# A change to a kernel

A Trainium2 kernel in raw Bass. Each change is traced through the code before it is run; then its result is given, and at the end why.

## The inputs

From the reference program:

~~~python
D_MODEL = 1024
BATCH = 1
SEQ = 256
DEPTH = 2
GRID_W = 64
CTX_LEN = 256
EPS = 1e-6
ROPE_THETA = 10000.0
Q_BLOCK = 128
D_MIX = D_MODEL
DA_HEADS = 4
DA_QK = 32
DA_V = 2 * DA_QK
DA_WIDTH = DA_HEADS * DA_V
DA_IN = 2 * DA_HEADS * 2 * DA_QK + DA_HEADS * DA_V
SSD_HEADS = 8
SSD_P = 64
SSD_INNER = SSD_HEADS * SSD_P
SSD_GROUPS = 2
SSD_STATE = 64
SSD_CONV = 3
SSD_CHUNK = 128
SSD_CONV_DIM = SSD_INNER + 2 * SSD_GROUPS * SSD_STATE
SSD_IN = SSD_INNER + SSD_CONV_DIM + 2 * SSD_HEADS
MLA_HEADS = 4
MLA_Q_RANK = 256
MLA_KV_RANK = 128
MLA_NOPE = 64
MLA_ROPE = 32
MLA_V = 64
MLA_WIDTH = MLA_HEADS * MLA_V
MLA_IN = MLA_Q_RANK + MLA_KV_RANK + MLA_ROPE
MLA_SCALE = (MLA_NOPE + MLA_ROPE) ** -0.5
IN_WIDTH = DA_IN + SSD_IN + MLA_IN
N_EXPERTS = 16
N_GROUPS = 4
TOP_K = 2
D_EXPERT = 512
kernel_name = 'hybrid_dit_diffattn_ssd_mla_moe'
~~~

The reference program's inputs, by name, type and shape:

~~~text
x: float32 [1, 256, 1024]
c: float32 [1, 1024]
ctx: float32 [1, 256, 1024]
c_ctx: float32 [1024]
norm_mix_g: float32 [2, 1024]
norm_ffn_g: float32 [2, 1024]
w_mod: float32 [2, 1024, 6144]
b_mod: float32 [2, 6144]
w_in: float32 [2, 1024, 2480]
w_out: float32 [2, 1024, 1024]
da_lambda: float32 [2, 4, 32]
da_subln_g: float32 [2, 64]
ssd_conv_w: float32 [2, 3, 768]
ssd_conv_b: float32 [2, 768]
ssd_dt_bias: float32 [2, 2, 8]
ssd_a_log: float32 [2, 2, 8]
ssd_d: float32 [2, 8]
ssd_norm_g: float32 [2, 512]
mla_q_norm_g: float32 [2, 256]
mla_kv_norm_g: float32 [2, 128]
mla_w_uq: float32 [2, 256, 384]
mla_w_ukv: float32 [2, 128, 512]
router_w: float32 [1024, 16]
router_bias: float32 [16]
exp_w_gate: float32 [2, 16, 1024, 512]
exp_w_up: float32 [2, 16, 1024, 512]
exp_w_down: float32 [2, 16, 512, 1024]
final_norm_g: float32 [1024]
~~~

## The kernel

This version passes the check below. Parts that the changes do not touch are left out, as marked.

~~~python
import math
from contextlib import ExitStack
import numpy as np
import concourse.bass as bass
from concourse import mybir
ALU = mybir.AluOpType
ACT = mybir.ActivationFunctionType
F32 = mybir.dt.float32
I32 = mybir.dt.int32
BF16 = mybir.dt.bfloat16
AX = mybir.AxisListType
P = 128
DM = 1024
KT = DM // P
NCTX, NLAT = 256, 256
T = NCTX + NLAT
TT = T // P
DEPTH = 2
GRID_W = 64
EPS = 1e-6
DA_H, DA_QK, DA_V = 4, 32, 64
SSD_H, SSD_P, SSD_N, SSD_INNER = 8, 64, 64, 512
# ... lines 23 to 27 left out
NE, NG, DE = 16, 4, 512
DA_SCALE = DA_QK ** -0.5
MLA_SCALE = HD ** -0.5
V_BMOD, V_GMIX, V_GFFN, V_CONVW, V_CONVB, V_QG, V_KVG, V_SSDG, V_SUBG, V_FING, NVEC = (
# ... lines 32 to 38 left out
SLOT = 4096
HALF = DM // 2
BLOCK = 64
# ... lines 42 to 44 left out
PAIRS = 3
ROWS = 6144
ZERO_DMAS = 4
# ... lines 48 to 53 stand in the diff
def shape_constants():
    c = np.zeros((P, NCONST), np.float32)
    i = np.arange(P)
# ... lines 57 to 59 left out
    half = DA_QK // 2
# ... lines 61 to 126 left out
def hybrid_dit_kernel(nc, consts, x, c, ctx, c_ctx, norm_mix_g, norm_ffn_g, w_mod, b_mod, w_in, w_out, da_lambda,
# ... lines 128 to 130 left out
    with ExitStack() as stack:
        def sb(name, *shape, dtype=F32):
            return stack.enter_context(nc.sbuf_tensor(name, list(shape), dtype))
        sems = {}
        def S(name, layer=None):
            key = name if layer is None else f"{name}_{layer}"
            if key not in sems:
                sems[key] = stack.enter_context(nc.semaphore(key))
            return sems[key]
        FIRST_T = [0, 2]
# ... lines 141 to 143 left out
        ones = sb("ones", P, P)
        ones_mean = sb("ones_mean", P, P)
# ... lines 146 to 152 left out
        mod = sb("mod", P, DEPTH, 48, 2)
        gain = sb("gain", P, DEPTH, 2, KT, 2)
        wuq = sb("wuq", P, 2, DA_H * HD)
        wukv = sb("wukv", P, 512)
        rw = sb("rw", P, KT, NE)
        rstd = sb("rstd", P, T)
        small = sb("small", P, 64)
        rt = sb("rt", P, 12, TT, NE)
# ... lines 161 to 167 left out
        arena = sb("arena", P, 21760)
        at = [0]
        def take(n, where=None):
            a = at[0] if where is None else where
            if where is None:
                at[0] += n
            return arena[:, a:a + n]
# ... lines 175 to 193 left out
        y_sums = [y_acc, rstd[:, :]]
# ... lines 195 to 221 left out
        late_at = 2 * SLOT
        y_tok2 = take(TT * DM, SLOT).rearrange("p (t n) -> p t n", n=DM)
# ... lines 224 to 229 stand in the diff
        slots = nc.dram_tensor("slots", (ROWS, DM), F32, kind="Internal").ap()
        ps = stack.enter_context(nc.psum_tensor("ps", [P, 8, 512], F32))
        chunks = []
        for g in range(3):
            chunks += [("mod", 0, g, k) for k in range(4)]
            if g == 0:
                chunks += [("in", 0, n, 0) for n in ("x", "bcv", "dtm", "qk", "z")]
        chunks += [("mod", 1, g, k) for g in range(3) for k in range(4)]
        chunks += [("out", 0, n, 0) for n in range(2)]
        after = [("in", 1, n, 0) for n in ("x", "bcv", "dtm", "qk", "z")] + [("out", 1, n, 0) for n in range(2)]
# ... lines 240 to 258 left out
        def first_column(layer, name, m):
            return P * FIRST_T[layer] if (name, m) in (("xbc", 5), ("lat", 0), ("lat", 1)) else 0
        def squares_of(name):
            return squares if name.endswith("ffn") else u
        NORMS = ["0mix", "0ffn", "1mix", "1ffn", "final"]
        eights = {n: 8 * i for i, n in enumerate(NORMS)}
        squares_base = dict(zip(NORMS, (0, 8, 16, 16 + TT - FIRST_T[0], 24 + TT - FIRST_T[0])))
# ... lines 266 to 272 stand in the diff
            return int(layer == 0 and 2 <= s < 2 + MODS_LEFT)
        def tiles_before(layer):
            return (TT - FIRST_T[0]) * layer
# ... lines 276 to 296 left out
        n_vec_dmas, n_bcast_dmas = len(vec_loads), len(bcast_loads) + 1
        block = stack.enter_context(nc.Block())
        @block.tensor
        def _(pe):
# ... lines 301 to 304 left out
            def open_bank(name):
                i = len(entry)
                entry[name] = i
                if i >= 2:
                    pe.wait_ge(evacuated, i - 1)
                return ps[:, i % 2, :]
            def close_bank(last):
                last.then_inc(filled, 1)
            def read_back(name):
                pe.wait_ge(evacuated, entry[name] + 1)
            def tr(dst, src):
                n = src.shape[0]
                return nc.tensor.transpose(dst, src, ident[0:n, 0:n])
            def modulation(part):
# ... lines 319 to 327 left out
                if kk == 0 and group:
                    pe.wait_ge(S("mod_placed"), group)
                w = wait_chunk(("mod", l, g, kk)).rearrange("p (k n) -> p k n", k=2)
                for k2 in range(2):
                    k = 2 * kk + k2
                    for j in range(4):
                        last = nc.tensor.matmul(bank[32 * j:32 * j + 32, :], cond[:, k, :],
                                                w[:, k2, 512 * j:512 * j + 512], start=(k == 0), stop=(k == 7),
                                                tile_position=(0, 32 * j))
# ... lines 337 to 350 left out
            def norm_mean(name, c0):
                pe.wait_ge(S("squares_summed"), NORMS.index(name) + 1)
                bank = open_bank(f"ms{name}")
                close_bank(nc.tensor.matmul(bank[:, 0:T - c0], ones_mean[:, :], rstd[:, c0:T], start=True, stop=True))
            def feature_major(name, w, n, c0, ready=None, width=P, row=0):
                bank = open_bank(name)
                for k in range(KT):
                    if ready is not None:
                        pe.wait_ge(S("u_ready"), ready + 2 * (k + 1))
# ... lines 360 to 486 left out
            def scan_tiles(l):
# ... lines 488 to 511 left out
                for i, t in enumerate(tiles):
# ... lines 513 to 516 left out
                    for d in range(2):
                        pe.wait_ge(S("xdt_ready"), 2 * tiles_before(l) + 2 * i + d + 1)
                        pe.wait_ge(S("w_ready", l), 2 * i + d + 1)
                        for hh in range(SSD_H):
                            last = nc.tensor.matmul(ps[:, 4, 64 * hh:64 * hh + 64], ews[i % 2][d][:, hh, :],
                                                    xdt_of(i, d)[:, 64 * hh:64 * hh + 64], start=(d == 0 and hh == 0),
                                                    stop=(d == 1 and hh == 7), skip_group_check=True)
                        for g in range(2):
# ... lines 525 to 531 stand in the diff
                    if i + 2 < len(tiles):
                        scores(i + 2)
                        cast_rows(i + 2, 0)
                        spare(SCAN_MODS[2])
# ... lines 536 to 542 stand in the diff
                close_bank(last)
            def attention(l):
                units = attention_units(l)
                before, groups_before = units0 * l, units0 // DA_H * l
                pe.wait_ge(S("roped"), l + 1)
                for s in range(len(units) - DA_H + LAG_TURN + 1):
# ... lines 549 to 554 left out
                    if s < len(units):
# ... lines 556 to 558 left out
                        pair = 2 + 2 * (s % 2)
# ... lines 560 to 571 left out
                    if 0 <= n < len(units):
# ... lines 573 to 577 left out
                        if n >= 1 and units[n - 1][3] == NCTX:
                            pe.wait_ge(S("probs_t_ready"), before + n)
                            if nk > NCTX:
                                pe.wait_ge(S("mod_placed"), DEPTH * DEPTH_GROUPS)
# ... lines 582 to 587 left out
                    if 0 <= n < len(units):
# ... lines 589 to 594 left out
                        for k in range(nk // P):
                            last = nc.tensor.matmul(ps[:, g % 2, 64 * hh:64 * hh + 64], probs_t[:, n % 2, k, :],
# ... lines 597 to 600 left out
                    if g is not None:
                        pe.wait_ge(S("o_ready"), groups_before + g + 1)
                        for m in range(2):
                            last = tr(ps[:, g % 2, 256 + P * m:256 + P * m + P],
                                      o_sb[:, units[DA_H * g][0] == "ml", P * m:P * m + P])
# ... lines 606 to 611 stand in the diff
                    for m in range(4):
                        name = f"mix{l}{4 * n + m}"
                        bank = open_bank(name)
                        for k in range(KT):
# ... lines 616 to 643 stand in the diff
                pe.wait_ge(S("chosen_ready"), l + 1)
                bank = open_bank(f"places{l}")
                chosen = chosen_bf
                for t in tiles:
                    for t2 in range(FIRST_T[l], t):
                        nc.tensor.matmul(bank[:, NE * t:NE * t + NE], ones_bf, chosen[:, t2, :],
                                         start=(t2 == FIRST_T[l]), stop=False)
                    nc.tensor.matmul(bank[:, NE * t:NE * t + NE], tri_bf, chosen[:, t, :],
# ... lines 652 to 656 left out
            def experts(l):
# ... lines 658 to 661 left out
                with pe.Fori(0, n_more + 1) as p:
# ... lines 663 to 670 left out
                    def gate_up(b):
# ... lines 672 to 674 left out
                        pair = pairs_gu[o % PAIRS]
                        for k in range(KT):
                            x_k = x_t[:, b % 2, k % 4, BLOCK * (k // 4):BLOCK * (k // 4) + BLOCK]
                            for half in range(2):
                                a = DE * k + 256 * half
                                last = nc.tensor.matmul(
                                    ps[BLOCK * half:BLOCK * half + BLOCK, 2 + b % 2, :].rearrange("p (s n) -> p s n", s=2),
                                    x_k, pair[:, :, a:a + 256], start=(k == 0), stop=(k == KT - 1),
                                    tile_position=(0, BLOCK * half))
# ... lines 684 to 689 left out
                    def project_down(b):
# ... lines 691 to 695 left out
                        for f in range(4):
                            for half in range(2):
                                last = nc.tensor.matmul(
# ... lines 699 to 701 left out
                                    tile_position=(0, BLOCK * half))
# ... lines 703 to 724 left out
            for l in range(DEPTH):
                pe.sem_inc(S("gu_done", l), len(expert_blocks(l)))
                pe.sem_inc(S("down_done", l), len(expert_blocks(l)))
# ... lines 728 to 750 left out
            for l in range(DEPTH):
# ... lines 752 to 764 left out
                rotate(l)
                scan_tiles(l)
# ... lines 767 to 772 stand in the diff
                places(l)
                experts(l)
                add_experts(l)
            norm_mean("final", NCTX)
            for t in (2, 3):
                for half in range(2):
                    bank = open_bank(f"out{t}{half}")
                    for m in range(4):
                        k = 4 * half + m
                        pe.wait_ge(S("u_ready"), ready_base["final"] + k + 1)
# ... lines 783 to 785 left out
        def _(dve):
            step = Tally(S("vector_step"))
            read = Tally(evacuated)
            def link(ins):
                dve.wait_ge(step.sem, step.by(ins))
            def claim(name):
                assert read.n == entry[name], (name, read.n, entry[name])
                dve.wait_ge(filled, read.n + 1)
                return ps[:, read.n % 2, :]
            def emptied(ins):
                read.by(ins)
# ... lines 797 to 799 left out
            tt, ts, stt = v.tensor_tensor, v.tensor_scalar, v.scalar_tensor_tensor
            def modulation(part):
                l, g, kk = part
                group = DEPTH_GROUPS * l + g
                if kk == 3:
                    dve.wait_ge(S("mod_chunk_used"), 4 * group + 4)
                    v.tensor_copy(modrow[:, :], ps[:, MOD_BANK, :]).then_inc(S("modrow_ready"), 1)
# ... lines 807 to 809 left out
                tt(mod[:, l, 16 * g:16 * g + 16, :].rearrange("p (j s) c -> p j s c", s=4),
                   ps[:, MOD_BANK, :].rearrange("p (s j r) -> p j s r", s=4, j=4)[:, :, :, 0:2],
                   vec[:, l, 16 * g:16 * g + 16].rearrange("p (j s) -> p j s", s=4).unsqueeze(3)
                   .to_broadcast([P, 4, 4, 2]), ALU.add).then_inc(S("mod_placed"), 1)
                dve.wait_ge(S("mod_placed"), group + 1)
                if g != 1:
                    n, at_v = (0, V_GMIX) if g == 0 else (1, V_GFFN)
                    scale = mod[:, l, 8:16, :] if g == 0 else mod[:, l, 32:40, :]
                    stt(gain[:, l, n, :, :], scale, 1.0,
                        vec[:, l, at_v:at_v + KT].unsqueeze(2).to_broadcast([P, KT, 2]), ALU.add,
                        ALU.mult).then_inc(S("gain_ready"), 1)
# ... lines 821 to 825 left out
            def add_square(name, c0, k):
# ... lines 827 to 830 left out
                ins = tt(rstd[:, c0:T], sq[:, 0, c0:T] if k == 1 else rstd[:, c0:T], sq[:, k, c0:T], ALU.add)
                if k < KT - 1:
                    link(ins)
# ... lines 834 to 845 stand in the diff
            def project(l):
                first = FIRST_T[l]
                for m in range(6):
                    c0 = first_column(l, "xbc", m)
                    bank = claim(f"xbc{l}{m}")[:, 0:T - c0].rearrange("p (s t) -> p s t", t=NCTX)
                    acc = xbc[:, m, c0:T].rearrange("p (s t) -> p s t", t=NCTX)
# ... lines 852 to 854 left out
                    emptied(stt(acc[:, :, 0:255], bank[:, :, 1:256], w[:, 2:3], acc[:, :, 0:255], ALU.mult, ALU.add))
# ... lines 856 to 864 left out
            def take_steps(l):
                if l == 0:
                    dve.wait_ge(S("bcast_landed"), 16 * n_bcast_dmas)
# ... lines 868 to 904 left out
            def rotate(l):
# ... lines 906 to 916 left out
                v.tensor_copy(km[NOPE:HD, 1:4, :], km[NOPE:HD, 0:1, :].to_broadcast([ROPE, 3, T])).then_inc(
# ... lines 918 to 920 left out
            def steps_one(l):
                dve.wait_ge(S("dt_exp"), 2 * l + 1)
                ts(sc[:, 3, :], sc[:, 2, :], 1.0, None, ALU.add).then_inc(S("dt_u"), 1)
# ... lines 924 to 949 left out
            def scan_states(l):
# ... lines 951 to 969 left out
                dve.sem_inc(S("states_done"), 1)
            def scan_tiles(l):
# ... lines 972 to 993 left out
                for i, t in enumerate(tiles):
                    if i:
# ... lines 996 to 1002 stand in the diff
                                  ps[:, 5:7, 256 * d:256 * d + 256].rearrange("p g (h n) -> p g h n", h=4),
                                  sc[:, 3, 32 * d + 8 * t:32 * d + 8 * t + 8].rearrange("p (g h) -> p g h", g=2)
                                  .unsqueeze(3).to_broadcast([P, 2, 4, SSD_P]), ALU.mult)
                    link(last)
                    link(tt(y_sum, y_sum, y_two, ALU.add))
                    tt(y_sum, y_sum, ps[:, 4, :], ALU.add).then_inc(S("y_banks_read", l), 1)
                    dve.wait_ge(S("y_banks_read", l), i + 1)
# ... lines 1010 to 1016 stand in the diff
                        masked_scores(i + 2)
                        clamp(i + 2, 0)
                        spare(SCAN_MODS[2])
                    if i:
                        y_turned(l, t - 1)
# ... lines 1022 to 1030 stand in the diff
                    last = ts(u[:, 2 + m, P * t:P * t + P], bank[:, P * m:P * m + P],
                              vec[:, l, V_SSDG + m:V_SSDG + m + 1], None, ALU.mult)
                emptied(last)
            def lam(l):
                lv = bcast[:, l, B_LAM:B_LAM + 128].rearrange("p (a b n) -> p a b n", a=2, b=2)
                link(tt(o_sq[:, 0:64].rearrange("p (a n) -> p a n", a=2), lv[:, :, 0, :], lv[:, :, 1, :], ALU.mult))
                v.tensor_reduce(small[:, 4:6], o_sq[:, 0:64].rearrange("p (a n) -> p a n", a=2), AX.X,
                                ALU.add).then_inc(S("lam_sums"), 1)
                dve.wait_ge(S("lam_exp"), l + 1)
                link(tt(small[:, 8:9], small[:, 7:8], small[:, 6:7], ALU.subtract))
                link(ts(small[:, 8:9], small[:, 8:9], lam_init(l), None, ALU.subtract))
            def attention(l):
# ... lines 1043 to 1045 left out
                for s in range(len(units) - DA_H + LAG_PLACE + 1):
                    if s == 2:
                        y_turned(l, TT - 1)
                    if s < len(units):
                        kind, t, hh, nk = units[s]
                        nm = 2 if kind == "da" else 1
                        pair = 2 + 2 * (s % 2)
# ... lines 1053 to 1073 left out
            def take_out(l, g):
# ... lines 1075 to 1081 left out
                else:
# ... lines 1083 to 1085 left out
                    v.tensor_reduce(small[:, 12:16], sq, AX.X, ALU.add).then_inc(S("o_squared"), 1)
            def norm_out(l, g):
                kind, t, _, _ = attention_units(l)[DA_H * g]
                if kind == "da":
                    ob = o_sb[:, 0, :].rearrange("p (h n) -> p h n", n=DA_V)
                    dve.wait_ge(S("o_rstd"), units0 // 8 * l + t - FIRST_T[l] + 1)
                    tt(ob, ob, small[:, 12:16].unsqueeze(2).to_broadcast([P, DA_H, DA_V]),
                       ALU.mult).then_inc(S("o_ready"), 1)
            def place_out(l, g):
                kind, t, _, _ = attention_units(l)[DA_H * g]
                dve.wait_ge(S("o_turned"), units0 // DA_H * l + g + 1)
                bank = ps[:, g % 2, 256:512].rearrange("p (m n) -> p m n", n=P)
                if kind == "da":
                    ts(u[:, 0:2, P * t:P * t + P], bank, vec[:, l, V_SUBG:V_SUBG + 1], 1.0 - lam_init(l), ALU.mult,
# ... lines 1100 to 1108 stand in the diff
                        last = stt(h[:, m, a:a + NCTX], bank[:, a - c0:a - c0 + NCTX],
                                   mod[:, l, V_GATE_MIX + m, s:s + 1], h[:, m, a:a + NCTX], ALU.mult, ALU.add)
                    emptied(last)
                    if m:
                        add_square(f"{l}ffn", c0, m - 1)
                add_square(f"{l}ffn", c0, KT - 1)
            def add_experts(l, norm_name):
                tiles = range(FIRST_T[l], TT)
                def add_squares(i):
                    dve.wait_ge(S("squares"), squares_base[norm_name] + i + 1)
                    cols = slice(P * tiles[i], P * tiles[i] + P)
                    ins = v.tensor_reduce(rstd[:, cols], u[:, :, cols].rearrange("p k t -> p t k"), AX.X, ALU.add)
                    if i == len(tiles) - 1:
                        ins.then_inc(S("squares_summed"), 1)
# ... lines 1123 to 1129 left out
                for i, t in enumerate(tiles):
                    if i + 1 < len(tiles):
                        combine(i + 1)
                    for half in range(2):
# ... lines 1134 to 1139 left out
                        emptied(last)
# ... lines 1141 to 1143 left out
            def router(l):
                f = FIRST_T[l]
                lg, aff, sel, pair, w1, w2, w3, oh1, oh2, sm, key, msk = (rt[:, s, f:TT, :] for s in range(12))
                n = TT - f
                def g4(ap):
# ... lines 1149 to 1157 stand in the diff
                link(tt(sel, aff, bcast[:, l, B_RB:B_RB + NE].unsqueeze(1).to_broadcast([P, n, NE]), ALU.add))
# ... lines 1159 to 1169 stand in the diff
                link(v.tensor_reduce(gs, pr, AX.X, ALU.max))
                link(v.tensor_reduce(gb, gs, AX.X, ALU.max))
                link(tt(gk, gs, gb.to_broadcast([P, n, 4]), ALU.is_equal))
# ... lines 1173 to 1181 stand in the diff
                for oh in (oh1, oh2):
                    link(v.tensor_reduce(w3[:, :, 0:1], sm, AX.X, ALU.max))
                    link(tt(key, sm, w3[:, :, 0:1].to_broadcast([P, n, NE]), ALU.is_equal))
                    link(tt(key, key, cst[:, C_PE:C_PE + NE].unsqueeze(1).to_broadcast([P, n, NE]), ALU.mult))
                    link(v.tensor_reduce(w3[:, :, 0:1], key, AX.X, ALU.max))
                    link(tt(oh, key, w3[:, :, 0:1].to_broadcast([P, n, NE]), ALU.is_equal))
# ... lines 1188 to 1196 left out
                count = bank[:, NE * TT:NE * TT + NE]
# ... lines 1198 to 1208 left out
                ts(slot_ids[:, f:TT, :], slot_sum[:, f:TT, :], -1.0, None, ALU.add).then_inc(S("slots_ready"), 1)
# ... lines 1210 to 1222 left out
                v.tensor_copy(passes[:, l:l + 1], small[:, 25:26]).then_inc(S("passes_ready"), 1)
# ... lines 1224 to 1227 left out
            def experts(l):
                nb = len(expert_blocks(l))
                dve.sem_inc(S("y_ready", l), 2)
                for k in range(2):
                    dve.sem_inc(S(f"y_stored{k}", l), 32)
                dve.wait_ge(S("passes_ready"), l + 1)
                n_more = v.value_load(passes[0:1, l:l + 1], min_val=0, max_val=TT - 1)
                with dve.Fori(0, n_more + 1) as p:
# ... lines 1236 to 1240 left out
                    def take_y(b):
                        dve.wait_ge(S("down_done", l), p * nb + (nb + b + 1))
                        dve.wait_ge(S(f"y_stored{b % 2}", l), p * (16 * nb) + 32 * (b // 2 + 1))
                        v.tensor_copy(y_sb[:, b % 2, :], ps[:, 6 + b % 2, :]).then_inc(S("y_ready", l), 1)
# ... lines 1245 to 1250 left out
            v.memset(ones[:, :], 1.0).then_inc(S("ones_ready"), 1)
            v.memset(ones_mean[:, :], 1.0 / DM).then_inc(S("ones_ready"), 1)
# ... lines 1253 to 1261 left out
            dve.sem_inc(S("cond_ready"), 1)
# ... lines 1263 to 1304 left out
        def _(act):
            a = nc.scalar.activation
            step = Tally(S("scalar_step"))
            def link(ins):
                act.wait_ge(step.sem, step.by(ins))
            def wait_evac(name):
                act.wait_ge(evacuated, entry[name] + 1)
            def exp_and_ln():
                nc.scalar.preload_act_table_set("natural_log_exp_and_others")
            def rsqrt(dst, src, sem, scale=1.0, bias=0.0):
                link(a(dst, src, ACT.Ln, scale=scale, bias=bias))
                a(dst, dst, ACT.Exp, scale=-0.5).then_inc(sem, 1)
            def norm(name, c0, source, gains, shifts):
                if name in ("1mix", "final"):
                    for t in range(TT if name == "1mix" else NLAT // P):
                        t = t if name == "1mix" else NCTX // P + t
                        wait_evac(f"{source}{t}1")
                        cols = slice(P * t, P * t + P)
                        a(u[:, :, cols], h[:, :, cols], ACT.Square).then_inc(S("squares"), 1)
# ... lines 1324 to 1331 stand in the diff
                    act.wait_ge(S("u_scaled"), eights[name] + k + 1)
                    if gains is None:
                        a(u[:, k, c0:T], u[:, k, c0:T], ACT.Identity,
                          scale=vec[:, 0, V_FING + k:V_FING + k + 1]).then_inc(S("u_ready"), 1)
                    else:
                        for s in range(c0 // NCTX, 2):
                            cols = u[:, k, NCTX * s:NCTX * s + NCTX]
                            a(cols, cols, ACT.Identity, scale=gains[1][:, k, s:s + 1],
                              bias=shifts[:, k, s:s + 1]).then_inc(S("u_ready"), 1)
            def project(l):
                for m in range(6):
                    act.wait_ge(filled, entry[f"xbc{l}{m}"] + 1)
                    c0 = first_column(l, "xbc", m)
                    a(xbc[:, m, c0:T], ps[:, entry[f"xbc{l}{m}"] % 2, 0:T - c0], ACT.Identity,
                      scale=vec[:, l, V_CONVW + 6 + m:V_CONVW + 7 + m],
# ... lines 1347 to 1362 left out
            def steps(l):
                act.wait_ge(S("dt_abs"), l + 1)
                a(sc[:, 2, :], sc[:, 1, :], ACT.Exp, scale=-1.0).then_inc(S("dt_exp"), 1)
# ... lines 1366 to 1368 left out
            def scan(l):
# ... lines 1370 to 1372 left out
                a(sc[:, 5, :], sc[:, 10, :], ACT.Exp).then_inc(S("decays_ready"), 1)
# ... lines 1374 to 1377 left out
                def decays(i, d):
                    act.wait_ge(S("decay_clamped", l), 2 * i + d + 1)
                    a(ews[i % 2][d], ews[i % 2][d], ACT.Exp).then_inc(S("decay_exp", l), 1)
                decays(0, 0)
                decays(0, 1)
                decays(1, 0)
# ... lines 1384 to 1392 stand in the diff
                units = attention_units(l)
                mx, nb, rs, rr = (stats[:, s] for s in range(4))
                act.wait_ge(S("lam_sums"), l + 1)
                a(small[:, 6:8], small[:, 4:6], ACT.Exp).then_inc(S("lam_exp"), 1)
                for s in range(len(units) - DA_H + LAG_OUT + 1):
                    if s < len(units):
# ... lines 1399 to 1403 left out
                        for m in range(nm):
                            last = a(probs[:, s % 3, m, 0:nk], ps[:, 2 + 2 * (s % 2) + m, 0:nk], ACT.Exp,
                                     scale=DA_SCALE if kind == "da" else MLA_SCALE, bias=nb[:, s, m:m + 1],
# ... lines 1407 to 1409 left out
                    if 0 <= n < len(units):
# ... lines 1411 to 1414 left out
                        nc.scalar.copy(probs_t[:, n % 2, 0:nk // P, :],
# ... lines 1416 to 1418 left out
                    if g is not None and units[DA_H * g][0] == "da":
                        t = units[DA_H * g][1]
                        act.wait_ge(S("o_squared"), units0 // 8 * l + t - FIRST_T[l] + 1)
# ... lines 1422 to 1435 stand in the diff
                nb = len(blocks)
                act.sem_inc(S("x_turned", l), X_BUFFERS)
# ... lines 1438 to 1440 left out
                with act.Fori(0, n_more + 1) as p:
# ... lines 1442 to 1450 left out
                    def copy_x(b):
                        act.wait_ge(S("x_turned", l), p * nb + (X_BUFFERS + b + 1))
                        act.wait_ge(S("gu_done", l), p * nb + (nb + b - 1))
                        nc.scalar.copy(x_t[:, b % 2, :, :], ps[:, 4, :].rearrange("p (j s) -> p j s", s=P)).then_inc(
                            S("x_t_ready", l), 1)
                    def silu(b):
                        act.wait_ge(S("gu_done", l), p * nb + (nb + b + 1))
                        a(silu_g, ps[:, 2 + b % 2, 0:256], ACT.Silu).then_inc(S("silu_done", l), 1)
                    def copy_hidden(b):
                        act.wait_ge(S("hid_turned", l), p * nb + (b + 1))
                        nc.scalar.copy(hid_t, ps[:, 5, 0:256].rearrange("p (j s) -> p j s", s=P)).then_inc(
# ... lines 1462 to 1489 left out
                act.sem_inc(S("all_stored", l), 1)
                exp_and_ln()
                act.wait_ge(S("gates_ready"), l + 1)
                for t in range(f, TT):
                    act.wait_ge(S(f"y_back{t}", l), 32)
                    a(y_tok[:, t, :], y_tok[:, t, :], ACT.Identity, scale=gates[:, t, 0:1]).then_inc(
# ... lines 1496 to 1501 left out
            a(small[:, 32:48], ps[:, entry["conds"] % 2, 0:2 * KT], ACT.Exp, scale=-1.0).then_inc(S("cond_exp"), 1)
# ... lines 1503 to 1519 left out
            norm("final", NCTX, "y1", None, None)
        @block.gpsimd
        def _(pool):
            g = nc.gpsimd
            def hb(ap):
                return ap.unsqueeze(2).to_broadcast([P, SSD_H, SSD_P])
            def xs(t):
                return xbc[:, 0:4, P * t:P * t + P].rearrange("p m (a n) -> p m a n", a=2)
# ... lines 1528 to 1533 stand in the diff
                for t in range(FIRST_T[l], TT):
                    for k in range(2):
# ... lines 1536 to 1539 left out
                for t in range(FIRST_T[l], TT):
                    for k, dst in enumerate((y_tok, y_tok2)):
# ... lines 1542 to 1544 left out
            for dst, src in bcast_loads:
                g.dma_start(dst, src).then_inc(S("bcast_landed"), 16)
            g.dma_start(wuq[:, :, :], mla_w_uq[0].rearrange("(k p) n -> p k n", p=P)).then_inc(S("wu_landed", 0), 16)
            g.dma_start(wukv[:, :], mla_w_ukv[0]).then_inc(S("wu_landed", 0), 16)
            g.dma_start(rw[:, :, :], router_w.rearrange("(k p) e -> p k e", p=P)).then_inc(S("bcast_landed"), 16)
            for l in range(DEPTH):
# ... lines 1551 to 1587 left out
                rows(1, 1)
                weights(0, 0)
                weights(0, 1)
# ... lines 1591 to 1597 stand in the diff
                        rows(i + 2, 1)
# ... lines 1599 to 1605 stand in the diff
                experts(l)
        @block.sync
        def _(sp):
            held = {}
            def chunk_source(key):
                kind, l, n, k = key
                if kind == "mod":
# ... lines 1613 to 1681 left out
            for k in range(ZERO_DMAS):
                n = ROWS * DM // (P * ZERO_DMAS * 256)
                sp.dma_start(slots.rearrange("(z p r) n -> z p (r n)", z=ZERO_DMAS, p=P)[k].rearrange(
                    "p (r n) -> p r n", n=256), zeros[:, :].unsqueeze(1).to_broadcast([P, n, 256])).then_inc(
# ... lines 1686 to 1714 left out
~~~

## The check

Each version is built for the chip and then run in the instruction-level simulator with its race detector on. The run must end, and the outputs must be finite and agree with the reference within bounds. A version can fail by a data race, a semaphore race, a deadlock, NaN or inf, wrong values, a read of memory that it has not written, or a refusal by the build. The simulator fills memory that was never written with NaN and refuses most reads of bytes that still belong to an earlier tile.

## Change 1, to the kernel above

~~~diff
--- before.py
+++ after.py
@@ -48,6 +48,7 @@
 MOD_BANK = 7
 DEPTH_GROUPS = 3
 SCAN_MODS = (1, 1, 1)
+ROUTER_BANK = 5
 MODS_LEFT = 13
 MOD_PARTS = [(l, g, kk) for l in range(DEPTH) for g in range(DEPTH_GROUPS) for kk in range(5)]
 LAG_OUT, LAG_NORM, LAG_TURN, LAG_PLACE = 7, 8, 9, 10
@@ -224,6 +225,12 @@
         tri_bf, ones_bf = (take(P // 2, late_at + 64 * i).bitcast(BF16) for i in range(2))
         chosen_bf = take(TT * NE // 2, late_at + 128).bitcast(BF16).rearrange("p (t e) -> p t e", e=NE)
         pairs_of = take(NE * NE, late_at + 256).rearrange("p (a b) -> p a b", b=NE)
+        logits_row = take(T, late_at + 1024)
+        rwg = take(2 * KT * NE, late_at + 1536).rearrange("p (s k e) -> p s k e", s=2, e=NE)
+        rws = take(KT * NE, late_at + 1792).rearrange("p (k e) -> p k e", e=NE)
+        shift_sum = take(2 * NE, late_at + 1920)
+        shift_rows = take(2 * NE, late_at + 1952).rearrange("p (s e) -> p s e", e=NE)
+        rstd_tok = take(TT, late_at + 1984)
         vecrows = take(DEPTH * P, 2 * TT * DM).rearrange("p (l n) -> p l n", l=DEPTH)
         tok = y_tok
         squares = take(KT * T, 0).rearrange("p (k t) -> p k t", t=T)
@@ -266,7 +273,7 @@
         ready_base = dict(zip(NORMS, (0, 16, 32, 48, 56)))
         units0 = len(attention_units(0))
         def ut_count(layer, t, half):
-            return 2 * (TT * layer + t - FIRST_T[layer]) + half
+            return 2 * TT * layer + half * (TT - FIRST_T[layer]) + t - FIRST_T[layer]
         def turned_probs(n, nk):
             return ps[:, 6 if nk == NCTX else 6 + n % 2, :]
         def mod_in_attention(layer, s):
@@ -525,7 +532,7 @@
                             r = slice(64 * g, 64 * g + 64)
                             last = nc.tensor.matmul(ps[:, 5 + g, 256 * d:256 * d + 256], xbc[r, 5, P * t:P * t + P],
                                                     state[r, d, t, :], start=True, stop=True)
-                    last.then_inc(S("y_summed", l), 1)
+                    last.then_inc(S("y_summed"), 1)
                     if i + 1 < len(tiles):
                         cast_rows(i + 1, 1)
                         spare(SCAN_MODS[1])
@@ -536,7 +543,7 @@
                     if i:
                         y_transposes(l, t - 1, i)
             def y_transposes(l, t, count):
-                pe.wait_ge(S("y_normed", l), count)
+                pe.wait_ge(S("y_normed"), tiles_before(l) + count)
                 bank = open_bank(f"yT{l}{t}")
                 for m in range(4):
                     last = tr(bank[:, P * m:P * m + P], y_sums[(t - FIRST_T[l]) % 2][:, P * m:P * m + P])
@@ -606,6 +613,13 @@
                         last.then_inc(S("o_turned"), 1)
             def out_projection(l):
                 c0 = P * FIRST_T[l]
+                def route(k):
+                    read_back(f"mix{l}{k}")
+                    for s in range(c0 // NCTX, 2):
+                        cols = slice(NCTX * s, NCTX * s + NCTX)
+                        last = nc.tensor.matmul(ps[32 * s:32 * s + NE, ROUTER_BANK, cols], rwg[:, s, k, :], h[:, k, cols],
+                                                start=(k == 0), stop=(k == KT - 1), tile_position=(0, 32 * s))
+                    return last
                 pe.wait_ge(S("o_placed"), (units0 * l + len(attention_units(l))) // DA_H)
                 for n in range(2):
                     w = wait_chunk(("out", l, n, 0)).rearrange("p (k n) -> p k n", n=512)
@@ -616,28 +630,38 @@
                             last = nc.tensor.matmul(bank[:, 0:T - c0], w[:, k, P * m:P * m + P], u[:, k, c0:T],
                                                     start=(k == 0), stop=(k == KT - 1))
                         close_bank(last)
+                        if name == f"mix{l}1":
+                            pe.wait_ge(S("router_scaled"), l + 1)
+                            bank = open_bank(f"shift{l}")
+                            cols = slice(NE * (c0 // NCTX), 2 * NE)
+                            close_bank(nc.tensor.matmul(bank[:, cols], ones[:, :], shift_sum[:, cols], start=True,
+                                                        stop=True))
+                        if 4 * n + m:
+                            route(4 * n + m - 1)
                     free_chunk(("out", l, n, 0), name)
+                route(KT - 1).then_inc(S("routed"), 1)
+            def token_means(l):
+                pe.wait_ge(S("squares_summed"), NORMS.index(f"{l}ffn") + 1)
+                bank = open_bank(f"mst{l}")
+                for i, t in enumerate(range(FIRST_T[l], TT)):
+                    last = nc.tensor.matmul(bank[:, 2 * i:2 * i + 2], rstd[:, P * t:P * t + P], ones_mean[:, 0:2],
+                                            start=True, stop=True)
+                close_bank(last)
             def router(l):
-                c0 = P * FIRST_T[l]
-                bank = open_bank(f"logits_t{l}")
-                for k in range(KT):
-                    pe.wait_ge(S("u_ready"), ready_base[f"{l}ffn"] + (2 if l == 0 else 1) * (k + 1))
-                    last = nc.tensor.matmul(bank[0:NE, 0:T - c0], rw[:, k, :], u[:, k, c0:T], start=(k == 0),
-                                            stop=(k == KT - 1))
-                close_bank(last)
-                read_back(f"logits_t{l}")
+                pe.wait_ge(S("logits_copied"), l + 1)
                 bank = open_bank(f"logits{l}")
                 for t in range(FIRST_T[l], TT):
-                    last = tr(bank[:, NE * t:NE * t + NE], rstd[0:NE, P * t:P * t + P])
+                    last = tr(bank[:, NE * t:NE * t + NE], logits_row[0:NE, P * t:P * t + P])
                 close_bank(last)
             def to_rows(l):
-                for t in range(FIRST_T[l], TT):
-                    for half in range(2):
+                for half in range(2):
+                    pe.wait_ge(S("u_ready"), ready_base[f"{l}ffn"] + (2 if l == 0 else 1) * (4 * half + 4))
+                    for t in range(FIRST_T[l], TT):
                         n = ut_count(l, t, half)
                         if n >= 2:
                             pe.wait_ge(S("ut_taken"), n - 1)
                         for m in range(4):
-                            last = tr(ps[:, 2 + half, P * m:P * m + P], u[:, 4 * half + m, P * t:P * t + P])
+                            last = tr(ps[:, 2 + n % 2, P * m:P * m + P], u[:, 4 * half + m, P * t:P * t + P])
                         last.then_inc(S("ut_turned"), 1)
             def places(l):
                 tiles = range(FIRST_T[l], TT)
@@ -767,6 +791,7 @@
                 attention(l)
                 out_projection(l)
                 c0 = P * FIRST_T[l]
+                token_means(l)
                 norm_mean(f"{l}ffn", c0)
                 router(l)
                 to_rows(l)
@@ -834,12 +859,16 @@
                 else:
                     ins.then_inc(S("squares_summed"), 1)
             def norm(name, c0):
+                if name in ("0ffn", "1ffn"):
+                    n = (T - c0) // P
+                    bank = claim(f"mst{name[0]}")[:, 0:2 * n].rearrange("p (t c) -> p t c", c=2)
+                    emptied(ts(rstd_tok[:, 0:n], bank[:, :, 0], EPS, None, ALU.add))
                 bank = claim(f"ms{name}")
                 emptied(ts(rstd[:, c0:T], bank[:, 0:T - c0], EPS, None, ALU.add))
                 if name == "0mix":
                     spare(4)
                 dve.wait_ge(S("rstd_ready"), NORMS.index(name) + 1)
-                for k in range(KT):
+                for k in range(0 if name in ("0ffn", "1ffn") else KT):
                     if name == "0mix" and k == 2:
                         spare(1)
                     tt(u[:, k, c0:T], h[:, k, c0:T], rstd[:, c0:T], ALU.mult).then_inc(S("u_scaled"), 1)
@@ -996,7 +1025,7 @@
                         y_norm(l, t - 1)
                     if i + 1 < len(tiles):
                         clamp(i + 1, 1)
-                    dve.wait_ge(S("y_summed", l), i + 1)
+                    dve.wait_ge(S("y_summed"), tiles_before(l) + i + 1)
                     y_sum = y_sums[i % 2]
                     for d, dst in ((1, y_two), (0, y_sum)):
                         last = tt(dst.rearrange("p (g h n) -> p g h n", g=2, h=4),
@@ -1010,7 +1039,7 @@
                     dve.wait_ge(S("skip_ready"), tiles_before(l) + i + 1)
                     link(tt(y_sum, y_sum, y_skip, ALU.add))
                     dve.wait_ge(S("z_ready"), l + 1)
-                    tt(y_sum, y_sum, z[:, t, :], ALU.mult).then_inc(S("y_gated", l), 1)
+                    tt(y_sum, y_sum, z[:, t, :], ALU.mult).then_inc(S("y_gated"), 1)
                     if i + 1 < len(tiles):
                         spare(SCAN_MODS[1])
                     if i + 2 < len(tiles):
@@ -1022,9 +1051,9 @@
                 y_norm(l, TT - 1)
             def y_norm(l, t):
                 i = t - FIRST_T[l]
-                dve.wait_ge(S("y_gated", l), i + 1)
-                dve.wait_ge(S("y_squared", l), i + 1)
-                ts(y_sums[i % 2], y_sums[i % 2], small[:, 0:1], None, ALU.mult).then_inc(S("y_normed", l), 1)
+                dve.wait_ge(S("y_gated"), tiles_before(l) + i + 1)
+                dve.wait_ge(S("y_squared"), tiles_before(l) + i + 1)
+                ts(y_sums[i % 2], y_sums[i % 2], small[:, 0:1], None, ALU.mult).then_inc(S("y_normed"), 1)
             def y_turned(l, t):
                 bank = claim(f"yT{l}{t}")
                 for m in range(4):
@@ -1100,9 +1129,26 @@
                        ALU.mult).then_inc(S("o_placed"), 1)
                 else:
                     v.tensor_copy(u[:, 6:8, P * t:P * t + P], bank).then_inc(S("o_placed"), 1)
+            def scale_router(l):
+                dve.wait_ge(S("bcast_landed"), 16 * n_bcast_dmas)
+                dve.wait_ge(S("gain_ready"), 2 * DEPTH)
+                dve.wait_ge(S("mod_placed"), DEPTH * DEPTH_GROUPS)
+                for s in range(FIRST_T[l] // 2, 2):
+                    tt(rwg[:, s], rw[:, :, :], gain[:, l, 1, :, s].unsqueeze(2).to_broadcast([P, KT, NE]), ALU.mult)
+                    link(tt(rws, rw[:, :, :], mod[:, l, 24:32, s].unsqueeze(2).to_broadcast([P, KT, NE]), ALU.mult))
+                    ins = v.tensor_reduce(shift_sum[:, NE * s:NE * s + NE], rws.rearrange("p k e -> p e k"), AX.X, ALU.add)
+                    if s == 0:
+                        link(ins)
+                ins.then_inc(S("router_scaled"), 1)
             def add_mixed(l):
                 c0 = P * FIRST_T[l]
+                scale_router(l)
                 for m in range(KT):
+                    if m == 2:
+                        bank = claim(f"shift{l}")
+                        s0 = c0 // NCTX
+                        emptied(v.tensor_copy(shift_rows[:, s0:2, :],
+                                              bank[:, NE * s0:2 * NE].rearrange("p (s e) -> p s e", e=NE)))
                     bank = claim(f"mix{l}{m}")
                     for s in range(c0 // NCTX, 2):
                         a = NCTX * s
@@ -1149,9 +1195,15 @@
                     return ap.rearrange("p t (g e) -> p t g e", g=NG)
                 v.tensor_copy(tri_bf, tri[0])
                 v.tensor_copy(ones_bf, ones[:, :])
-                emptied(v.tensor_copy(rstd[0:NE, P * f:T], claim(f"logits_t{l}")[0:NE, 0:T - P * f]))
                 bank = claim(f"logits{l}")[:, 0:TT * NE].rearrange("p (t e) -> p t e", e=NE)[:, f:TT, :]
-                emptied(v.tensor_copy(lg, bank))
+                dve.wait_ge(S("rstd_tok_ready"), l + 1)
+                link(tt(lg, bank, rstd_tok[:, 0:n].unsqueeze(2).to_broadcast([P, n, NE]), ALU.mult))
+                if l == 0:
+                    lg_s, shift_s = lg.rearrange("p (s t) e -> p s t e", t=2), shift_rows.unsqueeze(2).to_broadcast(
+                        [P, 2, 2, NE])
+                else:
+                    lg_s, shift_s = lg, shift_rows[:, 1:2, :].to_broadcast([P, n, NE])
+                emptied(tt(lg_s, lg_s, shift_s, ALU.add))
                 dve.wait_ge(S("logits_exp"), l + 1)
                 link(ts(aff, aff, 1.0, None, ALU.add))
                 link(v.reciprocal(aff, aff))
@@ -1159,11 +1211,12 @@
                 s4 = g4(sel)
                 pr = pair.rearrange("p t (g e) -> p t g e", g=NG)
                 pr2 = w1.rearrange("p t (g e) -> p t g e", g=NG)
-                for t in range(n):
-                    tt(pr[:, t, :, 0:3], s4[:, t, :, 0:3], s4[:, t, :, 1:4], ALU.add)
-                    tt(pr2[:, t, :, 0:2], s4[:, t, :, 0:2], s4[:, t, :, 2:4], ALU.add)
-                    link(tt(pr[:, t, :, 3:4], s4[:, t, :, 0:1], s4[:, t, :, 3:4], ALU.add))
-                    link(tt(pr[:, t, :, 0:2], pr[:, t, :, 0:2], pr2[:, t, :, 0:2], ALU.max))
+                pr, pr2, s4 = (ap.rearrange("p t g e -> p (t g) e") for ap in (pr, pr2, s4))
+                tt(pr[:, :, 0:3], s4[:, :, 0:3], s4[:, :, 1:4], ALU.add)
+                tt(pr2[:, :, 0:2], s4[:, :, 0:2], s4[:, :, 2:4], ALU.add)
+                link(tt(pr[:, :, 3:4], s4[:, :, 0:1], s4[:, :, 3:4], ALU.add))
+                link(tt(pr[:, :, 0:2], pr[:, :, 0:2], pr2[:, :, 0:2], ALU.max))
+                pr = pair.rearrange("p t (g e) -> p t g e", g=NG)
                 gs = w2[:, :, 0:4]
                 gb = w2[:, :, 4:5]
                 gk = w2[:, :, 8:12]
@@ -1173,9 +1226,7 @@
                 link(tt(gk, gk, cst[:, C_PG:C_PG + NG].unsqueeze(1).to_broadcast([P, n, 4]), ALU.mult))
                 link(v.tensor_reduce(gb, gk, AX.X, ALU.max))
                 link(tt(gk, gk, gb.to_broadcast([P, n, 4]), ALU.is_equal))
-                for t in range(n):
-                    last = v.tensor_copy(g4(msk)[:, t], gk[:, t, :].unsqueeze(2).to_broadcast([P, NG, 4]))
-                link(last)
+                link(v.tensor_copy(g4(msk), gk.unsqueeze(3).to_broadcast([P, n, NG, 4])))
                 link(tt(sm, sel, msk, ALU.mult))
                 link(ts(msk, msk, -1.0, 1e30, ALU.add, ALU.mult))
                 link(tt(sm, sm, msk, ALU.add))
@@ -1324,8 +1375,22 @@
                 for k in range(KT if name not in ("1mix", "final") else 0):
                     wait_evac("h31" if source is None else f"{source}{k}")
                     a(squares_of(name)[:, k, c0:T], h[:, k, c0:T], ACT.Square).then_inc(S("squares"), 1)
+                routed = name in ("0ffn", "1ffn")
+                if routed:
+                    l, n = int(name[0]), (T - c0) // P
+                    act.wait_ge(S("routed"), l + 1)
+                    for s in range(c0 // NCTX, 2):
+                        cols = slice(NCTX * s, NCTX * s + NCTX)
+                        last = nc.scalar.copy(logits_row[0:NE, cols], ps[32 * s:32 * s + NE, ROUTER_BANK, cols])
+                    last.then_inc(S("logits_copied"), 1)
+                    wait_evac(f"mst{l}")
+                    rsqrt(rstd_tok[:, 0:n], rstd_tok[:, 0:n], S("rstd_tok_ready"))
                 wait_evac(f"ms{name}")
                 rsqrt(rstd[:, c0:T], rstd[:, c0:T], S("rstd_ready"))
+                if routed:
+                    wait_evac(f"logits{l}")
+                    a(rt[:, 1, FIRST_T[l]:TT, :], rt[:, 0, FIRST_T[l]:TT, :], ACT.Exp,
+                      scale=-1.0).then_inc(S("logits_exp"), 1)
                 if gains is not None:
                     act.wait_ge(S("gain_ready"), gains[0])
                 for k in range(KT):
@@ -1384,9 +1449,9 @@
                 for i in range(n):
                     if i + 1 < n:
                         decays(i + 1, 1)
-                    act.wait_ge(S("y_gated", l), i + 1)
+                    act.wait_ge(S("y_gated"), tiles_before(l) + i + 1)
                     link(a(y_two, y_sums[i % 2], ACT.Square, accum_out=small[:, 1:2]))
-                    rsqrt(small[:, 0:1], small[:, 1:2], S("y_squared", l), 1.0 / SSD_INNER, small[:, 20:21])
+                    rsqrt(small[:, 0:1], small[:, 1:2], S("y_squared"), 1.0 / SSD_INNER, small[:, 20:21])
                     if i + 2 < n:
                         decays(i + 2, 0)
             def attention(l):
@@ -1422,14 +1487,12 @@
                         rsqrt(small[:, 12:16], small[:, 12:16], S("o_rstd"), 1.0 / DA_V, small[:, 20:21])
             def experts(l):
                 f = FIRST_T[l]
-                wait_evac(f"logits{l}")
-                lg, aff = rt[:, 0, f:TT, :], rt[:, 1, f:TT, :]
-                a(aff, lg, ACT.Exp, scale=-1.0).then_inc(S("logits_exp"), 1)
-                for t in range(f, TT):
-                    for half in range(2):
-                        act.wait_ge(S("ut_turned"), ut_count(l, t, half) + 1)
+                for half in range(2):
+                    for t in range(f, TT):
+                        n = ut_count(l, t, half)
+                        act.wait_ge(S("ut_turned"), n + 1)
                         nc.scalar.copy(u_tok[:, t, :].rearrange("p (k q) -> p k q", q=P)[:, :, 64 * half:64 * half + 64],
-                                       ps[:, 2 + half, :].rearrange("p (q k) -> p k q", k=KT)).then_inc(
+                                       ps[:, 2 + n % 2, :].rearrange("p (q k) -> p k q", k=KT)).then_inc(
                             S("ut_taken"), 1)
                 nc.scalar.preload_act_table_set("silu_and_others")
                 blocks = expert_blocks(l)
@@ -1528,6 +1591,10 @@
             def xb(ap):
                 return ap.rearrange("p (m a) -> p m a", a=2).unsqueeze(3).to_broadcast([P, 4, 2, SSD_P])
             def experts(l):
+                cols = slice(P * FIRST_T[l], T)
+                pool.wait_ge(S("rstd_ready"), NORMS.index(f"{l}ffn") + 1)
+                for k in range(KT):
+                    g.tensor_tensor(u[:, k, cols], h[:, k, cols], rstd[:, cols], ALU.mult).then_inc(S("u_scaled"), 1)
                 pool.wait_ge(S("zeros_stored"), 16 * ZERO_DMAS)
                 pool.wait_ge(S("ut_taken"), ut_count(l, TT - 1, 1) + 1)
                 pool.wait_ge(S("slots_ready"), l + 1)
@@ -1591,7 +1658,7 @@
                 x_dt(1, 0)
                 weights(1, 0)
                 for i in range(len(tiles) - 1):
-                    pool.wait_ge(S("y_summed", l), i + 1)
+                    pool.wait_ge(S("y_summed"), tiles_before(l) + i + 1)
                     x_dt(i + 1, 1)
                     if i + 2 < len(tiles):
                         rows(i + 2, 0)
@@ -1599,7 +1666,7 @@
                     weights(i + 1, 1)
                     if i + 2 < len(tiles):
                         x_dt(i + 2, 0)
-                    pool.wait_ge(S("y_gated", l), i + 1)
+                    pool.wait_ge(S("y_gated"), tiles_before(l) + i + 1)
                     skip(i + 1)
                     if i + 2 < len(tiles):
                         weights(i + 2, 0)
~~~

### Trace

1. Hunks in order.
- `ROUTER_BANK = 5`.
- Six arena views at `late_at` + 1024 to +1988.
- `ut_count` goes half-major.
- `y_summed`, `y_normed`, `y_gated`, `y_squared` lose their layer suffix.
- PE: `route(k)` into bank 5, a `shift{l}` bank after mix1, `token_means`, `router` transposing `logits_row`, `to_rows` alternating banks 2 and 3.
- DVE: `mst` claim, no `u` scaling for ffn, `scale_router`, `shift_rows`, a new `lg` formula, merged group loops.
- ACT: copies of the logits, `rstd_tok`, an early `logits_exp`, new copy order.
- Pool: h*rstd into `u`.

2. Arena. `late_at` = 8192. `pairs_of` ends at 8704. `logits_row` 9216..9728, `rwg` 9728..9984 (2*8*16 = 256), `rws` to 10112, `shift_sum` to 10144, `shift_rows` to 10176, `rstd_tok` to 10180, below 21760. No overlap with each other or with `y_tok2` (4096..8192). Is another tensor live at 9216..10180 during out projection? `squares` occupies 0..4096 then, so attention's arena data is already treated as dead there. The remaining arena tenants and the chunk placement are left out and stay open.

3. Semaphores made global. `tiles_before(1)` = 4. Layer 0 raises `y_gated` to 4; layer 1, tiles 2 and 3, waits for 5 and 6. Each of the four has one incrementing engine (PE, PE's counterpart DVE, or ACT). The printed waits by DVE, ACT, PE and Pool all carry the offset. Eight semaphores become four and four new names appear, so the total does not grow.

4. `scale_router`. `rw` is covered by `bcast_landed`, whose count includes the `+ 1`. `gain_ready` 4 is two gains per layer, and `mod_placed` 6 is all groups. Both are raised by DVE earlier, and PE attention already waits for 6. `rws` is linked before the reduce, and the s=0 reduce is linked before `rws` is overwritten. `router_scaled` follows the link behind both `rwg` writes. Layer 1 runs s=1 only.

5. Bank order. PE opens mix0, mix1, shift, mix2; DVE claims mix0, mix1, then at m=2 shift, then mix2. Shift takes the bank of mix0 after its evacuation. `name` still means the mix bank at `free_chunk`. Then PE opens mst, ms, logits, and DVE claims mst, ms, logits. The asserts in `claim` hold.

6. Does routing read finished `h`? `route(0)` runs at m=1, after `router_scaled`; it waits through `read_back` for mix0's final stt. A middle trip, m=5, calls `route(4)`, and after the loop `route(7)` waits for mix7. DVE's mix m needs only a closed bank and ACT's square of m-1, so there is no cycle.

7. Bank 5 accumulation. s=0 writes partitions 0..15, columns 0..255; s=1 writes 32..47, columns 256..511. Both groups set start at k=0. The Trainium skill's PSUM page limits the clear to bank and quadrant, so neither group clears the other. Earlier score reads of bank 5 end before `o_placed`, which PE waits for. ACT copies only after `routed`. The expert phase uses bank 5 for `hid_t` much later, behind ACT's work.

8. Algebra. The old logits were rw^T(h*rstd*gain + shift). The new ones are rstd*(rw*gain)^T h + rw^T shift. Slot 1 of `gain` is the ffn one, built from scale 32:40; 24:32 is the second half of group 1, ahead of it. `shift_sum` sums k per partition and the ones matmul sums partitions onto all 128 rows. Consistent.

9. `token_means`: lhsT is `rstd` [128, 128 tokens] and rhs `ones_mean` [128, 2], giving [tokens, 2] per tile. Later starts clear bits, not data. DVE overwrites `rstd` only after ms, which PE issues later and completes in order. `rstd_tok` has EPS added, then Ln and Exp, and DVE waits for `rstd_tok_ready`. In layer 1, n = 2 and indices 0..1 match tiles 2, 3.

10. Cross waits. ACT: routed, copy, mst, ms, `rstd_ready`, then evacuation of logits. PE's router needs only `logits_copied`. DVE's `lg` needs that bank and `rstd_tok_ready`, both earlier. Then ACT's Exp gives `logits_exp`, and afterwards ACT takes Pool's `u_scaled`. Pool needs `rstd_ready` only. Nothing points back.

11. Could two incrementers of `u_scaled` meet one wait? DVE gives 1..8, Pool 9..16, DVE 17..24. DVE's 1mix waits for the third `rstd_ready`, which ACT issues after consuming all sixteen; Pool's second batch waits for the fourth. They are ordered. Pool overwrites `u` after PE's last projection, because ms lies between. Its operands are all SBUF, so no PSUM operand reaches Pool. Later `rstd` writes follow ACT's use of all Pool results.

12. `to_rows`. Layer 0 gives n = 0..3 for half 0 and 4..7 for half 1; layer 1 gives 8, 9, 10, 11. Banks are 2 + n%2 in both engines, and n waits `ut_taken` n-1, which frees n-2. Half 0 waits u_ready 16+8, half 1 16+16; layer 1 waits 48+4 and 48+8. Pool's final waits are 8 and 12. All match.

13. Shapes. `lg` splits to [P,2,2,16] with `shift_rows` broadcast; layer 1 broadcasts [P,1,16] to [P,2,16]. The merged (t g) has stride 4 throughout, since t steps 16. The msk copy has three free dims. The emptying `tt` reads no PSUM, but the one that did is linked before it. `pr` is restored to four dims before the reduce.

14. Weighing. No printed line yields a fault. The riskiest new access is `route` reading `rwg` and fresh `h` into bank 5; it closes with `pe.wait_ge(S("router_scaled"), l + 1)` and `read_back(f"mix{l}{k}")`. The remaining doubt is the unprinted arena tenancy at 9216..10180 while the out chunks are in use, which could show as a data race or as wrong values. The forecast is a pass.

Verdict before the run: it passes the check (chance of passing: 82 in 100).

### Result

The version passed the check. It also gave the right result on a Trainium2 chip.

## Why change 1 passed

A near version failed with a data race:

~~~text
RaceCondition: Single-core race (core 0)
READ(arena) without proper synchronization with prior op WRITE(arena) which is DVE instruction #913, but this READ is only synchronized with DVE instructions through #912.
Prior Instruction I-6151 : DVE TensorReduce wait:S[vector_step]>=325 out=[dt.float32@arena_set+10128:[[21760, 128], [1, 16]]] in=[dt.float32@arena_set+9984:[[21760, 128], [1, 16], [16, 8]]] op=AluOpType.add axis=AxisListType.X 
Current Instruction I-6152 : DVE TensorCopy out=[dt.float32@arena_set+10112:[[21760, 128], [1, 16]]] in=[dt.float32@arena_set+10128:[[21760, 128], [1, 16]]]  update:S[vector_step]++1
~~~

From that version to this one:

~~~diff
--- before.py
+++ after.py
@@ -634,5 +634,7 @@
                             pe.wait_ge(S("router_scaled"), l + 1)
                             bank = open_bank(f"shift{l}")
-                            close_bank(nc.tensor.matmul(bank[:, 0:2 * NE], ones[:, :], shift_sum, start=True, stop=True))
+                            cols = slice(NE * (c0 // NCTX), 2 * NE)
+                            close_bank(nc.tensor.matmul(bank[:, cols], ones[:, :], shift_sum[:, cols], start=True,
+                                                        stop=True))
                         if 4 * n + m:
                             route(4 * n + m - 1)
@@ -1138,9 +1140,5 @@
                     if s == 0:
                         link(ins)
-                if l:
-                    link(v.tensor_copy(shift_sum[:, 0:NE], shift_sum[:, NE:2 * NE]))
-                    dve.sem_inc(S("router_scaled"), 1)
-                else:
-                    ins.then_inc(S("router_scaled"), 1)
+                ins.then_inc(S("router_scaled"), 1)
             def add_mixed(l):
                 c0 = P * FIRST_T[l]
@@ -1149,5 +1147,7 @@
                     if m == 2:
                         bank = claim(f"shift{l}")
-                        emptied(v.tensor_copy(shift_rows, bank[:, 0:2 * NE].rearrange("p (s e) -> p s e", e=NE)))
+                        s0 = c0 // NCTX
+                        emptied(v.tensor_copy(shift_rows[:, s0:2, :],
+                                              bank[:, NE * s0:2 * NE].rearrange("p (s e) -> p s e", e=NE)))
                     bank = claim(f"mix{l}{m}")
                     for s in range(c0 // NCTX, 2):
~~~

The easiest place to break is `scale_router` in layer 1. There `range(FIRST_T[l] // 2, 2)` runs s=1 only, so `if s == 0: link(ins)` never waits for the reduce that writes `shift_sum[:, NE:2 * NE]`.

The near version then read those columns at once with `v.tensor_copy(shift_sum[:, 0:NE], shift_sum[:, NE:2 * NE])`. The message shows this pair: I-6151 writes 16 values at 10128 (8192 + 1920 + 16), and I-6152 reads them and writes 10112, synchronized only through DVE #912. The rule comes from the message and from the Trainium skill's Vector page: program order on DVE does not make a read after write safe. It needs a wait or an explicit drain.

This version has no such copy. `ins.then_inc(S("router_scaled"), 1)` sits on the last reduce, and PE executes `pe.wait_ge(S("router_scaled"), l + 1)` before its read. The copy had filled columns 0 to 15 for a matmul over all 32. Now `cols` is 16:32 in layer 1, the evacuation writes `shift_rows[:, s0:2, :]` with s0 = 1, and `lg` reads `shift_rows[:, 1:2, :]`, so every stage keeps to the half just written. In layer 0 the s=0 reduce is linked before s=1 overwrites `rws`.

The trace in hindsight. The forecast was right. Steps 4 and 6 carry it: `rws` is linked before its reduce, and PE waits for `router_scaled`. Step 4 notes "Layer 1 runs s=1 only" but does not ask who reads that unlinked reduce, and step 5 does not follow the column slices. Step 13 covers the last reader.

Step 10: "PE's router needs only `logits_copied`" is false. `open_bank` also waits on `evacuated` for the bank two entries back, `mst{l}`. DVE empties that bank once it is filled, so no cycle follows.

Step 2 infers from `squares` at 0..4096 that attention's data is dead, which says nothing of 9216..10180. That rested on left-out lines. The run found no race there, and the chip result was right.

To carry over. When a change makes a loop skip an iteration in one layer, check whether a wait inside that loop, such as `if s == 0: link(ins)`, is skipped too, and who next reads the unlinked DVE result on the same engine. Then check that each later stage is sliced to the half that this layer writes.
